# A change to a kernel

A Trainium2 kernel in raw Bass. Each change is traced through the code before it is run; then its result is given, and at the end why.

## The inputs

From the reference program:

~~~python
D_MODEL = 1024
BATCH = 1
SEQ = 512
DEPTH = 2
GRID_W = 64
CTX_LEN = 256
HEAD_DIM = 64
BLOCK = 128
EPS = 1e-6
ROPE_THETA = 10000.0
NEG_INF = -1e30
A_HEADS = 4
A_KV_HEADS = 2
WINDOW = 128
B_HEADS = 4
B_Q_RANK = 192
B_KV_RANK = 128
B_NOPE = 64
B_ROPE = 32
B_V = 64
C_HEADS = 4
C_QK = 32
C_V = 64
D_HEADS = 4
D_KV_HEADS = 2
N_EXPERTS = 16
CAPACITY_FACTOR = 2
D_EXPERT = 1024
A_COLS = A_HEADS * HEAD_DIM + 2 * A_KV_HEADS * HEAD_DIM
B_COLS = B_Q_RANK + B_KV_RANK + B_ROPE
C_COLS = 4 * C_HEADS * C_QK + C_HEADS * C_V
D_COLS = D_HEADS * HEAD_DIM + 2 * D_KV_HEADS * HEAD_DIM
IN_COLS = A_COLS + B_COLS + C_COLS + D_COLS
COL_SPLITS = (A_COLS, A_COLS + B_COLS, A_COLS + B_COLS + C_COLS)
MIX_WIDTH = A_HEADS * HEAD_DIM + B_HEADS * B_V + C_HEADS * C_V + D_HEADS * HEAD_DIM
kernel_name = "hybrid_parallel_heads_diffusion_block"
_drawn_inputs = setup_inputs
def setup_inputs(seed: int = 0) -> dict:
    key = jax.random.key(seed)
    ks = jax.random.split(key, 24)
    D, L = D_MODEL, DEPTH
    def nrm(i, shape, s):
        return jax.random.normal(ks[i], shape, jnp.float32) * s
    def gain(i, shape):
        return 1.0 + nrm(i, shape, 0.02)
    return {
        "x": nrm(0, (BATCH, SEQ, D), 1.0),
        "c": nrm(1, (BATCH, D), 1.0),
        "ctx": nrm(2, (BATCH, CTX_LEN, D), 1.0),
        "c_ctx": nrm(3, (D,), 1.0),
        "w_mod": nrm(4, (L, D, 6 * D), 0.5 * D ** -0.5),
        "b_mod": nrm(5, (L, 6 * D), 0.02),
        "g_attn": gain(6, (L, D)),
        "g_ffn": gain(7, (L, D)),
        "w_in": nrm(8, (L, D, IN_COLS), D ** -0.5),
        "a_sink": nrm(9, (L, A_HEADS), 0.5),
        "b_q_norm": gain(10, (L, B_Q_RANK)),
        "b_w_uq": nrm(11, (L, B_Q_RANK, B_HEADS * (B_NOPE + B_ROPE)), B_Q_RANK ** -0.5),
        "b_kv_norm": gain(12, (L, B_KV_RANK)),
        "b_w_ukv": nrm(13, (L, B_KV_RANK, B_HEADS * (B_NOPE + B_V)), B_KV_RANK ** -0.5),
        "c_lambda": nrm(14, (L, 4, C_QK), 0.1),
        "c_subln": gain(15, (L, C_V)),
        "d_q_norm": gain(16, (L, HEAD_DIM)),
        "d_k_norm": gain(17, (L, HEAD_DIM)),
        "w_out": nrm(18, (L, MIX_WIDTH, D), MIX_WIDTH ** -0.5),
        "w_router": nrm(19, (L, D, N_EXPERTS), D ** -0.5),
        "w_gate": nrm(20, (L, N_EXPERTS, D, D_EXPERT), D ** -0.5),
        "w_up": nrm(21, (L, N_EXPERTS, D, D_EXPERT), D ** -0.5),
        "w_down": nrm(22, (L, N_EXPERTS, D_EXPERT, D), D_EXPERT ** -0.5),
        "g_final": gain(23, (D,)),
    }
def setup_inputs(seed=0):
    import zlib
    import numpy as np
    out = dict(_drawn_inputs(seed))
    spreads = {}
    factors = {'g_attn': 8.0,
     'g_ffn': 5.832,
     'a_sink': 8.0,
     'b_q_norm': 8.0,
     'b_w_uq': 2.691,
     'b_kv_norm': 8.0,
     'c_lambda': 2.997,
     'c_subln': 8.0,
     'd_q_norm': 8.0,
     'd_k_norm': 8.0,
     'g_final': 2.905}
    for name, (base, spread) in spreads.items():
        noise = np.random.default_rng([zlib.crc32(name.encode()), seed]).standard_normal(out[name].shape)
        drawn = base * np.exp(spread * noise) if base else spread * noise
        out[name] = __import__('jax').numpy.asarray(drawn.astype(out[name].dtype))
    for name, factor in factors.items():
        out[name] = (out[name] * factor).astype(out[name].dtype)
    return out
~~~

## The kernel

This version passes the check below. Parts that the changes do not touch are left out, as marked.

~~~python
import math
from contextlib import ExitStack
import concourse.bass as bass
import numpy as np
from concourse import mybir
f32 = mybir.dt.float32
u32 = mybir.dt.uint32
ALU = mybir.AluOpType
ACT = mybir.ActivationFunctionType
AX = mybir.AxisListType
P = 128
D, L = 1024, 2
KD = D // P
CTX, LAT = 256, 512
TC, TL = CTX // P, LAT // P
TT = TC + TL
NTOK = CTX + LAT
EPS = 1e-6
NEG = -1e30
GRID_W = 64
HD = 64
B_NOPE, B_ROPE, B_QR, B_KVR = 64, 32, 192, 128
B_QK = B_NOPE + B_ROPE
C_QK = 32
IN_COLS = 2144
NE, FE = 16, 1024
# ... lines 27 to 34 stand in the diff
SCALE = [HD ** -0.5] * 4 + [B_QK ** -0.5] * 4 + [C_QK ** -0.5] * 8 + [HD ** -0.5] * 4
KTILE = [0] * 4 + [1, 2, 3, 4] + [5] * 4 + [6] * 4 + [7] * 4
LAST_SLOT = [0, 1, 2, 3, 4, 5, 6, 7, 9, 11, 13, 15, 16, 17, 18, 19]
# ... lines 38 to 57 left out
def attention_plan(tiles):
# ... lines 59 to 61 left out
    for s in range(n + LAG + 2):
        v = ready.get(s)
        i, at = divmod(s, SLOTS)
        jobs = []
        if at in QT_AT and i + 1 < len(tiles):
# ... lines 67 to 72 left out
        mult = None
        if v is not None or s >= n:
            mult, waiting = waiting, v
        plan.append((s if s < n else None, v, mult, jobs))
    last = len(tiles) - 1
# ... lines 78 to 84 left out
ACT_DONE = np.cumsum([uses_act(*s) for s in STEPS])
DVE_DONE = np.cumsum([uses_dve(*s) for s in STEPS])
def k_jobs(tau):
    out = []
    if 0 <= tau < NSTEP and SECTIONS[STEPS[tau][0]][0] in ("A", "C1", "D"):
        out.append(tau)
# ... lines 91 to 96 stand in the diff
    out = [("H", f) for f in range(KD)] + [("G", k) for k in range(KD)]
    return out + [("C", (t, h)) for h in range(2) for t in tiles]
def stage_of(st):
# ... lines 100 to 107 left out
def backbone_program(nc, A, out):
    ctx = ExitStack()
    with ctx:
        def sb(name, cols, dt=f32, rows=P):
            return ctx.enter_context(nc.sbuf_tensor(name, [rows, cols], dt))
        def sem(name):
            return ctx.enter_context(nc.semaphore(name))
        def view(tensor, p0, n, col, *dims):
            w = tensor.shape[1]
            return bass.AP(tensor, p0 * w + col, [[w, n], *[list(d) for d in dims]])
        X = sb("X", TT * D)
        ident = sb("ident", P)
        iota = sb("iota", LAT)
        mask = sb("mask", 2 * P)
        modrow = sb("modrow", L * 3 * 512)
        modcol = sb("modcol", L * 96)
        eff = sb("eff", L * 32)
        gtb = sb("gtb", 2 * D)
# ... lines 126 to 128 left out
        gcol = sb("gcol", L * 16)
# ... lines 130 to 133 left out
        wrt = sb("wrt", L * KD * NE)
# ... lines 135 to 137 left out
        scm = sb("scm", KD * 32)
# ... lines 139 to 149 left out
        ar = sb("arena", AR)
        LAMP = 22528
        M_RING = 6144
        FIN, FJ = 4096, 2048
        XN, HT0, WIN, PX = 0, 17664, 23808, 32000
        JUNK, T1, T2, T0 = PX, PX + 1024, PX + 1408, PX + 1792
        T1, T2, T0 = PX + 1024, PX + 1536, PX + 2048
        KN = PX + 2560
        BN = PX + 3328
        KR = PX + 3648
        CQT, CKVT = PX + 3744, PX + 4000
# ... lines 161 to 166 stand in the diff
        SW = (384, 256)
        RSTAGES = (2, 3)
        def places(l):
            at, p = RSTAGES[l] * QUAD * SLOT, {}
            for name, cols in (("XST", KD * SW[l]), ("HID", SW[l] // P * D), ("HIDT", KD * SW[l]), ("XG", SW[l] // P * D),
# ... lines 172 to 175 left out
            at = RSTAGES[l] * QUAD * SLOT
# ... lines 177 to 194 left out
        def bank(b, p0=0, n=P, col=0, w=512):
            t, c = BANKS[b]
            return t[p0:p0 + n, c + col:c + col + w]
        def bankv(b, p0, n, col, *dims):
            t, c = BANKS[b]
            return view(t, p0, n, c + col, *dims)
        s_const, s_x, s_bm = sem("consts_loaded"), sem("tokens_loaded"), sem("bias_loaded")
        s_bm0 = sem("bias_cleared")
        s_mused, s_scm, s_mrow, s_mT, s_mcol = (sem(n) for n in (
            "mod_slots_used", "silu_ready", "mod_row_ready", "mod_transposed", "mod_columns_ready"))
# ... lines 205 to 210 stand in the diff
        s_fin = sem("final_ready")
# ... lines 212 to 218 stand in the diff
            z.update(once)
        s_w = [sem(f"ring_slot{i}") for i in range(12)]
        def slot_filled(l, q, st, e):
# ... lines 222 to 227 left out
        NCONST = 7 + 12 * L
        rows = nc.dram_tensor("normed_rows", (NTOK, D), f32).ap()
        FP = [places(l) for l in range(L)]
        gfin = ar[:, XN:XN + D]
        @block.sync
# ... lines 233 to 238 stand in the diff
            load(iota[:, :], A["iota"], s_const)
            load(mask[:, :], A["mask"], s_const)
            load(rope[:, :], A["rope"], s_const)
            load(sinkn[:, :], A["a_sink"].rearrange("l h -> (l h)").partition_broadcast(P), s_const)
            for l in range(L):
                for h in range(4):
                    load(gD[:, l * 384 + h * 64:l * 384 + h * 64 + 64], A["d_q_norm"][l, :].partition_broadcast(P), s_const)
                for h in range(2):
                    load(gD[:, l * 384 + 256 + h * 64:l * 384 + 320 + h * 64], A["d_k_norm"][l, :].partition_broadcast(P), s_const)
                load(gC[:, l * 64:l * 64 + 64], A["c_subln"][l, :].partition_broadcast(P), s_const)
                load(gcol[:, l * 16:l * 16 + 8], A["g_attn"][l, :].rearrange("(k p) -> p k", p=P), s_const, True)
                load(gcol[:, l * 16 + 8:l * 16 + 16], A["g_ffn"][l, :].rearrange("(k p) -> p k", p=P), s_const, True)
# ... lines 251 to 276 stand in the diff
                    sp.wait_ge(Z[l - 1]["ffn_done"], l)
# ... lines 278 to 288 stand in the diff
                with sp.Fori(0, NQ) as q:
                    for st in range(12):
                        m, hf, kh = stage_of(st)
                        w = A[("w_gate", "w_up", "w_down")[m]][l]
                        sp.wait_ge(z["wused"], q * 12 + (st + 1))
# ... lines 294 to 298 left out
            sp.wait_ge(Z[L - 1]["ffn_done"], L)
            F = FP[L - 1]
            load(gfin, A["g_final"].partition_broadcast(P), s_x)
            for t in range(TL):
# ... lines 303 to 312 stand in the diff
                base = done
                with pool.Fori(0, n) as i:
                    pool.wait_ge(s_pin, i + (base + 1))
                    nc.gpsimd.tensor_tensor(pw[:, 8:16], pw[:, 0:8], pw[:, 16:24], ALU.pow).then_inc(s_pout, 1)
                done += n
            for l in range(L):
                z = Z[l]
                powers(1 + 2 * TT)
                pool.wait_ge(z["proj"], NSTEP)
# ... lines 322 to 324 left out
                pool.wait_ge(s_xd, 16 * (l * TT + len(TILES[l])))
                for q in range(NQ):
                    pool.wait_ge(z["want"], q + 1)
                    for i in range(nx):
                        c = 8 + q if i == 2 else 2 * q + i
                        nc.gpsimd.indirect_dma_start(
                            out=ar[:, F["XG"] + i * D:F["XG"] + (i + 1) * D], out_offset=None, in_=rows,
                            in_offset=bass.IndirectOffsetOnAxis(ap=LIU[:, c:c + 1], axis=0),
                            bounds_check=NTOK - 1).then_inc(z["xg"], 16)
            powers(1)
        @block.tensor
        def _(pe):
            def mm(o, lhsT, rhs, start=True, stop=True):
                return nc.tensor.matmul(o, lhsT, rhs, start=start, stop=stop)
# ... lines 339 to 382 stand in the diff
                        _, _, nq, ncol = SECTIONS[sec]
# ... lines 384 to 398 stand in the diff
                    if 0 <= b < TT:
                        pe.wait_ge(z["bn"], b + 1)
                        if b:
                            pe.wait_ge(z["btev"], b)
# ... lines 403 to 406 left out
                        tr(bank(5, col=256, w=P), ar[:, BN + 192:BN + 320]).then_inc(z["bt"], 1)
                    b = tau - 2
                    if 0 <= b < TT:
                        pe.wait_ge(z["btev"], b + 1)
                        if b:
                            pe.wait_ge(z["bsa"], b)
                            pe.wait_ge(z["bsd"], b)
# ... lines 414 to 420 left out
                        mm(bank(7), ar[:, CKVT:CKVT + P], wukv[:, :]).then_inc(z["bs"], 1)
                    for i in k_jobs(tau - 1):
                        n = K_ORDER.index(i)
                        name = SECTIONS[STEPS[i][0]][0]
                        pe.wait_ge(z["kn"], n + 1)
                        if n >= 2:
                            pe.wait_ge(z["kt"], n - 1)
# ... lines 428 to 434 left out
                        last.then_inc(z["kpe"], 1)
                tiles, mj = TILES[l], 0
                def job(kind, i, r):
# ... lines 438 to 441 left out
                    else:
                        pe.wait_ge(z["bsd"], TT)
                        pe.wait_ge(z["bsa"], TT)
# ... lines 445 to 463 left out
                    mj += 1
                pe.wait_ge(z["kt"], len(K_ORDER))
                pe.wait_ge(z["pact"], int(ACT_DONE[-1]))
# ... lines 467 to 475 stand in the diff
                            pe.wait_ge(z["P"], s - 1)
                        rows = 96 if 4 <= slot < 8 else P
                        qa = QT + i % 2 * SLOTS * P + slot * P
# ... lines 479 to 496 left out
                    if pv is not None:
# ... lines 498 to 502 left out
                        kt = keys_of(tiles[i], LAST_SLOT[u])
                        for n, k in enumerate(kt):
                            a, b = PT + pv % 2 * NTOK + n * P, VV + k * 768 + VCOL[u]
                            last = mm(psO[:, u % 4 * P:(u % 4 + 1) * P], ar[:, a:a + P], ar[:, b:b + P], n == 0, n == len(kt) - 1)
                        last.then_inc(z["O"], 1)
                    for j in jobs:
                        job(*j)
# ... lines 510 to 516 stand in the diff
                    t, g = tl[n // 2], n % 2
                    pe.wait_ge(z["fxn"], n // 2 + 1)
                    if n >= 4:
                        pe.wait_ge(z["fhtev"], n + 1)
                    for c in range(4):
                        a = F["XN2"] + (t - F["t0"]) * D + (4 * g + c) * P
# ... lines 523 to 528 stand in the diff
                    c0 -= F["t0"] * P
                    for k in range(KD):
                        last = mm(bank(s, 0, NE, 0, n), wrt[:, l * P + k * NE:l * P + (k + 1) * NE],
                                  ar[:, F["HT2"] + k * F["n"] + c0:F["HT2"] + k * F["n"] + c0 + n], k == 0, k == KD - 1)
# ... lines 533 to 536 left out
                last.then_inc(z["lt"], 1)
# ... lines 538 to 541 left out
                last.then_inc(z["at"], 1)
                for n in range(2):
                    pe.wait_ge(z["dup"], 2 * l + n + 1)
                    tr(bank(5 + n, 0, P, 0, 48), ar[0:48, F["DUP"] + n * P:F["DUP"] + n * P + P], 48).then_inc(z["dupT"], 1)
# ... lines 546 to 551 left out
                def read(q, n):
                    if JL[n][0] == "G":
                        pe.wait_ge(z["ja"], q * nact + (n - KD + 1 + KD))
# ... lines 555 to 579 left out
                def big(q, st):
                    m, hf, kh = stage_of(st)
                    b0 = 3 * (hf if m == 2 else m)
# ... lines 583 to 607 left out
                pe.wait_ge(z["ja"], KD)
                pe.sem_inc(z["want"], 1)
                def quad(q, final):
# ... lines 611 to 632 left out
                    if not final:
# ... lines 634 to 637 left out
                        pe.sem_inc(z["want"], 1)
# ... lines 639 to 665 left out
                pe.sem_inc(z["ffn_done"], 1)
        @block.scalar
        def _(act):
            def a_(o, i, f=ACT.Copy, **kw):
                return nc.scalar.activation(o, i, f, **kw)
            act.wait_ge(s_const, 16 * NCONST)
            a_(sc[:, :], sc[:, :], ACT.Silu).then_inc(s_silu, 1)
            act.wait_ge(s_lamx, 1)
            for l in range(L):
                a_(lam[:, l * 8 + 2:l * 8 + 4], lam[:, l * 8:l * 8 + 2], ACT.Exp).then_inc(s_lamx, 1)
# ... lines 676 to 699 stand in the diff
                for tau in range(NSTEP + 4):
# ... lines 701 to 707 stand in the diff
                        if name == "B":
                            if t:
                                act.wait_ge(z["bsq"], 2 * t if l == 0 else 2 * t - min(t, TC))
                            if not noq:
                                a_(ar[:, JUNK:JUNK + B_QR], bank(b, w=B_QR), ACT.Square, accum_out=ss[:, 6:7]).then_inc(z["bsq"], 1)
                            a_(ar[:, JUNK + 256:JUNK + 384], bank(b, col=B_QR, w=B_KVR), ACT.Square,
                               accum_out=ss[:, 7:8]).then_inc(z["bsq"], 1)
                            act.wait_ge(z["pdve"], t + 1)
                            act.sem_inc(z["pact"], 1)
                        elif name == "A":
                            last = a_(ar[:, v:v + P], bank(b, col=384, w=P))
                            if t < TC:
                                n = K_ORDER.index(tau)
                                act.wait_ge(z["kpe"], n - 1)
# ... lines 722 to 725 left out
                            last.then_inc(z["pact"], 1)
                            if t < TC:
                                act.wait_ge(z["pact"], int(ACT_DONE[tau]))
                                act.wait_ge(z["kn"], n)
                                act.sem_inc(z["kn"], 1)
                        elif name == "C1":
                            n = K_ORDER.index(tau)
                            act.wait_ge(z["kpe"], n - 1)
                            if not noq:
                                a_(ar[:, QN + t * QNW + QN_AT["C1"]:QN + t * QNW + QN_AT["C1"] + 256], bank(b, w=256))
                            a_(ar[:, KN + n % 2 * 384:KN + n % 2 * 384 + 256], bank(b, col=256, w=256)).then_inc(z["pact"], 1)
                            act.wait_ge(z["pact"], int(ACT_DONE[tau]))
                            act.wait_ge(z["kn"], n)
                            act.sem_inc(z["kn"], 1)
                        elif name == "C2":
                            a_(ar[:, v + 384:v + 640], bank(b, w=256)).then_inc(z["pact"], 1)
                        else:
                            a_(ar[:, v + 640:v + 768], bank(b, col=384, w=P))
                            q0 = 256 if noq else 0
                            if t:
                                act.wait_ge(z["dsq"], 2 * t)
                            a_(ar[:, SQ + q0:SQ + 384], bank(b, col=q0, w=384 - q0), ACT.Square).then_inc(z["dsq"], 1)
                            act.wait_ge(z["dsq"], 2 * t + 1)
                            act.sem_inc(z["pact"], 1)
                    b = tau - 1
                    if 0 <= b < TT:
                        act.wait_ge(z["bt"], b + 1)
                        if b:
                            act.wait_ge(z["bs"], b)
# ... lines 755 to 758 left out
                        a_(ar[:, CKVT:CKVT + P], bank(5, col=256, w=P), ACT.Identity,
                           scale=bgcol[:, l * 3 + 2:l * 3 + 3]).then_inc(z["btev"], 1)
                    b = tau - 2
                    if 0 <= b < TT:
                        n = K_ORDER.index(b)
                        act.wait_ge(z["bs"], b + 1)
                        if n >= 2:
                            act.wait_ge(z["kpe"], n - 1)
                        a_(view(ar, 0, P, KN + n % 2 * 384, (96, 4), (1, 64)), bankv(7, 0, P, 0, (128, 4), (1, 64)))
                        a_(view(ar, 0, P, VV + b * 768 + 128, (64, 4), (1, 64)), bankv(7, 0, P, 64, (128, 4), (1, 64))).then_inc(z["bsa"], 1)
                    for i in k_jobs(tau - 1):
                        n = K_ORDER.index(i)
                        sec, t = STEPS[i]
                        name = SECTIONS[sec][0]
                        kb = 3 + n % 2
                        act.wait_ge(z["kpe"], n + 1)
                        if name == "B":
                            last = a_(view(ar, 0, 96, KT + NTOK + t * P, (NTOK, 4), (1, P)), bankv(kb, 0, 96, 0, (P, 4), (1, P)))
                        elif name == "C1":
                            last = a_(view(ar, 0, P, KT + 5 * NTOK + t * P, (NTOK, 2), (1, P)), bankv(kb, 0, P, 0, (P, 2), (1, P)))
                        else:
                            k0 = KT + (0 if name == "A" else 7) * NTOK + t * P
# ... lines 781 to 786 stand in the diff
                        act.wait_ge(z["T"], v + 1)
                        if v >= 2:
                            act.wait_ge(z["O"], v - 1)
                        w = min(len(keys_of(tiles[i], LAST_SLOT[u])), 4) * P
                        a = PT + v % 2 * NTOK
                        a_(ar[:, a:a + w], psT[:, 0:w]).then_inc(z["PTa"], 1)
# ... lines 793 to 815 left out
                for n in range(4):
                    act.wait_ge(z["fht"], n + 1)
                    a_(gtb[:, n * 512:(n + 1) * 512], bank(n)).then_inc(z["fhtev"], 1)
                for n in range(len(tl) * 2):
                    t, g = tl[n // 2], n % 2
                    act.wait_ge(z["fht"], 4 + n + 1)
# ... lines 822 to 834 left out
                a_(ar[:, F["PRB"] + c0:F["PRB"] + TT * NE], ar[:, F["PRB"] + c0:F["PRB"] + TT * NE], ACT.Exp).then_inc(z["pe_ex"], 1)
# ... lines 836 to 838 left out
                def modulated(x, b):
# ... lines 840 to 845 left out
                    a_(ar[:, a:a + 256], bank(b, w=256), ACT.Identity, scale=eff[:, k:k + 1],
                       bias=modcol[:, m:m + 1]).then_inc(z["ja"], 1)
# ... lines 848 to 856 left out
                with act.Fori(0, NQ - 1) as q:
                    gated(q, 0)
                    gated(q, 1)
                    for x in range(KD):
                        act.wait_ge(z["jp"], q * NJ + (KD + x + 1))
# ... lines 862 to 864 left out
            for t in range(TL):
                act.wait_ge(Z[L - 1]["ffn_done"], L)
                if t:
                    act.wait_ge(s_fin0, t)
                a_(ar[:, FJ:FJ + D], X[:, (TC + t) * D:(TC + t + 1) * D], ACT.Square, accum_out=ss[:, t:t + 1]).then_inc(s_fin0, 1)
        @block.vector
        def _(dve):
# ... lines 872 to 874 left out
            def link(ins):
                chain[0] += 1
                ins.then_inc(s_dve, 1)
                dve.wait_ge(s_dve, chain[0])
            def rsqrt(sums, n, count):
                link(V.tensor_scalar(pw[:, 0:n], sums, 1.0 / count, EPS, ALU.mult, ALU.add))
                powers[0] += 1
                dve.sem_inc(s_pin, 1)
# ... lines 883 to 890 left out
            V.tensor_copy(view(scm, 0, P, 0, (1, 2), (32, KD)), view(sc, 0, P, 0, (KD, 2), (1, KD))).then_inc(s_scm, 1)
# ... lines 892 to 896 left out
            dve.sem_inc(s_lamx, 1)
            dve.wait_ge(s_lamx, 1 + L)
            for l in range(L):
                init = 0.8 - 0.6 * math.exp(-0.3 * l)
                link(V.tensor_tensor(lam[:, l * 8 + 4:l * 8 + 5], lam[:, l * 8 + 3:l * 8 + 4], lam[:, l * 8 + 2:l * 8 + 3], ALU.subtract))
                link(V.tensor_scalar(lam[:, l * 8 + 5:l * 8 + 6], lam[:, l * 8 + 4:l * 8 + 5], -init, None, ALU.add))
# ... lines 903 to 927 stand in the diff
                V.tensor_tensor(view(ar, 0, P, T1, (2 * half, heads), (half, 2), (1, half)),
                                src(0, (2 * half, heads), (half, 2), (1, half)),
                                view(rope, 0, P, c, (0, heads), (0, 2), (1, half)), ALU.mult)
# ... lines 931 to 934 left out
            for l in range(L):
                z = Z[l]
                dve.wait_ge(z["sq"], TT)
                rsqrt(ss[:, 0:TT], TT, D)
# ... lines 939 to 953 stand in the diff
                            dve.wait_ge(z["pact"], int(ACT_DONE[tau]))
                        def src(col, *dims, b=b):
                            return bankv(b, 0, P, col, *dims)
                        if name == "B":
                            dve.wait_ge(z["bsq"], 2 * (t + 1) if l == 0 else 2 * (t + 1) - min(t + 1, TC))
# ... lines 959 to 964 left out
                            if t:
                                dve.wait_ge(z["bt"], t)
# ... lines 967 to 969 left out
                            dve.sem_inc(z["bn"], 1)
# ... lines 971 to 976 left out
                            dve.sem_inc(z["pdve"], 1)
                        else:
# ... lines 979 to 982 left out
                            if name == "D":
                                q0 = 256 if noq else 0
                                hq = q0 // 64
                                dve.wait_ge(z["dsq"], 2 * t + 1)
# ... lines 987 to 989 left out
                                dve.sem_inc(z["dsq"], 1)
# ... lines 991 to 1000 left out
                            if n >= 2:
                                dve.wait_ge(z["kpe"], n - 1)
# ... lines 1003 to 1014 left out
                            dve.sem_inc(z["pdve"], 1)
                            if n:
                                dve.wait_ge(z["kn"], n)
                            dve.sem_inc(z["kn"], 1)
                    b = tau - 2
                    if 0 <= b < TT:
                        n = K_ORDER.index(b)
                        noq = l == L - 1 and b < TC
                        dve.wait_ge(z["bs"], b + 1)
# ... lines 1024 to 1032 left out
                        if n >= 2:
                            dve.wait_ge(z["kpe"], n - 1)
                        link(V.tensor_copy(view(ar, 0, P, KN + n % 2 * 384 + 64, (96, 4), (1, 32)),
                                           view(ar, 0, P, KR + b % 3 * 32, (0, 4), (1, 32))))
                        dve.sem_inc(z["bsd"], 1)
                        dve.wait_ge(z["bsa"], b + 1)
                        if n:
                            dve.wait_ge(z["kn"], n)
                        dve.sem_inc(z["kn"], 1)
                tiles, mj = TILES[l], 0
                dve.wait_ge(z["qz"], l + 1)
                def job(kind, i, r):
# ... lines 1045 to 1064 left out
                    else:
# ... lines 1066 to 1068 left out
                        V.tensor_tensor(X[:, x:x + 512], X[:, x:x + 512], bank(7), ALU.add).then_inc(z["me"], 1)
# ... lines 1070 to 1072 left out
                for s, v, pv, jobs in PLANS[l]:
                    if v is not None and 8 <= v % TURNS < 12:
# ... lines 1075 to 1083 left out
                        V.scalar_tensor_tensor(ar[:, a:a + n], ar[:, b:b + n], kk[:, 0:1], ar[:, a:a + n],
                                               ALU.mult, ALU.add).then_inc(z["mixed"], 1)
                    if s is not None:
                        i, slot = divmod(s, SLOTS)
                        par = i % 2 * SLOTS + slot
                        kt = keys_of(tiles[i], slot)
# ... lines 1090 to 1266 left out
def shape_constants():
    col = np.arange(P)
    before = np.where(col[None, :] >= col[:, None], 0.0, NEG)
    after = np.where(col[None, :] <= col[:, None], 0.0, NEG)
# ... lines 1271 to 1302 left out
~~~

## The check

Each version is built for the chip and then run in the instruction-level simulator with its race detector on. The run must end, and the outputs must be finite and agree with the reference within bounds. A version can fail by a data race, a semaphore race, a deadlock, NaN or inf, wrong values, a read of memory that it has not written, or a refusal by the build. The simulator fills memory that was never written with NaN and refuses most reads of bytes that still belong to an earlier tile.

## Change 1, to the kernel above

~~~diff
--- before.py
+++ after.py
@@ -27,8 +27,8 @@
 CAP_L, CAP_C = 2 * LAT // NE, 2 * CTX // NE
 QUAD = 4
 NQ = NE // QUAD
-SECTIONS = [("B", 512, B_QR, 352), ("A", 0, 256, 512), ("C1", 864, 256, 512),
-            ("C2", 1376, 0, 256), ("D", 1632, 256, 512)]
+SECTIONS = [("B", 512, B_QR, 352), ("A", 0, 256, 512), ("C2", 1376, 0, 256), ("C1", 864, 256, 512),
+            ("D", 1632, 256, 512)]
 STEPS = [(sec, t) for sec in range(len(SECTIONS)) for t in range(TT)]
 NSTEP = len(STEPS)
 SLOTS = 20
@@ -91,6 +91,12 @@
     if 0 <= tau - 2 < TT:
         out.append(tau - 2)
     return out
+MOD_CHUNKS = [(l, r, k) for l in range(L) for r in range(3) for k in range(KD)]
+MOD_AT = {(3 * g + i // 4, 2 * (i % 4) + 1): KD + g * KD + i for g in range(3 * L - 1) for i in range(KD)}
+MOD_STEP = {n: at for at, n in MOD_AT.items()}
+MOD_T_AT = {3 * g + 2: g + 1 for g in range(3 * L - 1)}
+MOD_ADD_AT = {3 * g + 1: g + 1 for g in range(3 * L - 1)}
+MOD_SLOTS = 3
 K_ORDER = [j for tau in range(NSTEP + 3) for j in k_jobs(tau)]
 def jobs_of_quad(with_ctx):
     tiles = list(range(TT)) if with_ctx else list(range(TC, TT))
@@ -161,6 +167,7 @@
         SQ = PX + 4128
         KT, VV, QN = 0, 6144, 10752
         QNW = 1152
+        MS1, MS2 = QN + 640, 5 * NTOK
         QN_AT = {"A": 0, "B": 256, "C1": 640, "D": 896}
         QT, WOUT, PB, PT, OS = 17664, 23808, 32000, 32000 + 3072, 22784
         RING, SLOT = 0, 2048
@@ -205,6 +212,7 @@
         s_silu = sem("silu_done")
         s_dve = sem("dve_chain")
         s_pin, s_pout = sem("pow_base_ready"), sem("pow_done")
+        s_eff = sem("gains_ready")
         s_lamx = sem("lambda_exponents")
         s_fin0 = sem("final_squares")
         s_out = sem("out_stored")
@@ -212,7 +220,7 @@
         s_xd = sem("rows_stored")
         def sems(l, names):
             return {n: sem(f"{n}_{l}") for n in names.split()}
-        Z = [sems(l, "sq xn ht htev gt gtev win0 win1 proj pact pdve dsq bsq bn bt btev bs bsa bsd kn kpe kt "
+        Z = [sems(l, "sq xn ht htev htevd gt gtev win0 win1 proj pact pdve dsq bsq bn bt btev bs bsa bsd kn kpe kt "
                      "S nb P mixed T PTa PTd O Og mj me fxn_sq fxn fht fhtev wused st jp ja jd silu prod y qd xg want gt0") for l in range(L)]
         once = {n: sem(n) for n in "wb wo qz lg lgev lt pe_ex prb at dup dupT ffn_done xready".split()}
         for z in Z:
@@ -233,6 +241,8 @@
         def _(sp):
             def load(dst, src, s, columns=False):
                 sp.dma_start(dst, src, allow_slow_non_contiguous=columns).then_inc(s, 16)
+            load(X[:, 0:TC * D].rearrange("p (t d) -> p t d", t=TC), A["ctx"][0].rearrange("(t p) d -> p t d", p=P), s_x)
+            load(X[:, TC * D:].rearrange("p (t d) -> p t d", t=TL), A["x"][0].rearrange("(t p) d -> p t d", p=P), s_x)
             load(sc[:, 0:KD], A["c"].rearrange("b (k p) -> p (b k)", p=P), s_const, True)
             load(sc[:, KD:2 * KD], A["c_ctx"].rearrange("(k p) -> p k", p=P), s_const, True)
             load(ident[:, :], A["ident"], s_const)
@@ -251,26 +261,33 @@
                 load(bgcol[0:96, l * 3:l * 3 + 2], A["b_q_norm"][l, :].rearrange("(k p) -> p k", p=96), s_const, True)
                 load(bgcol[:, l * 3 + 2:l * 3 + 3], A["b_kv_norm"][l, :].rearrange("(p k) -> p k", k=1), s_const, True)
                 load(ar[:, LAMP + l * 128:LAMP + l * 128 + 128], A["c_lambda"][l].rearrange("a b -> (a b)").partition_broadcast(P), s_const)
+            def mod_chunk(n):
+                l, r, k = MOD_CHUNKS[n]
+                w = A["w_mod"][l, k * P:(k + 1) * P, r * 2048:(r + 1) * 2048]
+                if n < KD:
+                    load(ar[:, M_RING + n * SLOT:M_RING + (n + 1) * SLOT], w, s_w[n])
+                    return
+                i = (n - KD) % MOD_SLOTS
+                if n - KD >= MOD_SLOTS:
+                    sp.wait_ge(s_mused, n - MOD_SLOTS + 1)
+                elif i == 0:
+                    sp.wait_ge(s_mused, 1)
+                else:
+                    sp.wait_ge(s_mused, KD) if i == 1 else sp.wait_ge(Z[0]["ht"], 2 * TT)
+                if i == 0:
+                    load(gtb[:, :], w, s_w[n % 8])
+                elif i == 1:
+                    load(view(ar, 0, P, MS1, (QNW, 4), (1, 512)), w.rearrange("p (j n) -> p j n", j=4), s_w[n % 8])
+                else:
+                    load(ar[:, MS2:MS2 + SLOT], w, s_w[n % 8])
+            for n in range(KD):
+                mod_chunk(n)
             sp.wait_ge(s_bm0, 1)
             for j in range(4):
                 for s in range(2):
-                    load(view(ar, 32 * j + s, 1, PX, (1536, L), (512, 3), (1, 512)),
+                    load(view(modrow, 32 * j + s, 1, 0, (1536, L), (512, 3), (1, 512)),
                          A["b_mod"].rearrange("l (r j n) -> j l r n", r=3, j=4)[j:j + 1], s_bm)
-            def mod_chunk(n):
-                l, r, k = n // 24, n // 8 % 3, n % 8
-                if n >= 8:
-                    sp.wait_ge(s_mused, n - 7)
-                load(ar[:, M_RING + (n % 8) * SLOT:M_RING + (n % 8 + 1) * SLOT],
-                     A["w_mod"][l, k * P:(k + 1) * P, r * 2048:(r + 1) * 2048], s_w[n % 8])
-            for n in range(8):
-                mod_chunk(n)
-            load(X[:, 0:TC * D].rearrange("p (t d) -> p t d", t=TC), A["ctx"][0].rearrange("(t p) d -> p t d", p=P), s_x)
-            load(X[:, TC * D:].rearrange("p (t d) -> p t d", t=TL), A["x"][0].rearrange("(t p) d -> p t d", p=P), s_x)
-            for l in range(L):
-                load(wrt[:, l * P:(l + 1) * P].rearrange("p (k e) -> p k e", k=KD),
-                     A["w_router"][l].rearrange("(k p) e -> p k e", p=P), s_x)
-            for n in range(8, 48):
-                mod_chunk(n)
+            mod_next = [KD]
             for l in range(L):
                 z = Z[l]
                 if l:
@@ -278,11 +295,22 @@
                 load(wuq[0:96, :].rearrange("p (k n) -> p k n", k=2), A["b_w_uq"][l].rearrange("(k p) n -> p k n", p=96), z["wb"])
                 load(wukv[:, :], A["b_w_ukv"][l], z["wb"])
                 for sec, (_, c0, _, nc_) in enumerate(SECTIONS):
+                    while l == 0 and mod_next[0] < len(MOD_CHUNKS):
+                        n = mod_next[0]
+                        if sec < 2 or (n - MOD_SLOTS >= KD and MOD_STEP[n - MOD_SLOTS][0] >= (sec - 1) * TT):
+                            break
+                        mod_chunk(n)
+                        mod_next[0] += 1
                     if sec >= 2:
                         sp.wait_ge(z["proj"], (sec - 1) * TT)
                     at = WIN + sec % 2 * 4096
                     load(ar[:, at:at + KD * nc_].rearrange("p (k n) -> p k n", k=KD),
                          A["w_in"][l, :, c0:c0 + nc_].rearrange("(k p) n -> p k n", p=P), z[f"win{sec % 2}"])
+                if l == 0:
+                    assert mod_next[0] == len(MOD_CHUNKS)
+                    for k in range(L):
+                        load(wrt[:, k * P:(k + 1) * P].rearrange("p (k e) -> p k e", k=KD),
+                             A["w_router"][k].rearrange("(k p) e -> p k e", p=P), s_x)
                 sp.wait_ge(z["proj"], NSTEP)
                 load(ar[:, WOUT:WOUT + KD * D].rearrange("p (k n) -> p k n", k=KD),
                      A["w_out"][l].rearrange("(k p) n -> p k n", p=P), z["wo"])
@@ -303,10 +331,11 @@
                 sp.wait_ge(s_fin, t + 1)
                 load(out[0, t * P:(t + 1) * P, :], ar[:, FIN + t * D:FIN + (t + 1) * D], s_out)
             sp.wait_ge(s_out, 16 * TL)
+        PBANKS = (2, 3)
         POWS = [1 + 2 * TT + len(TILES[l]) + 1 for l in range(L)]
         @block.gpsimd
         def _(pool):
-            nc.gpsimd.memset(ar[:, PX:PX + L * 1536], 0.0).then_inc(s_bm0, 1)
+            nc.gpsimd.memset(modrow[:, :], 0.0).then_inc(s_bm0, 1)
             done = 0
             def powers(n):
                 nonlocal done
@@ -339,44 +368,49 @@
             def tr(o, in_, n=P):
                 return nc.tensor.transpose(o, in_, ident[0:n, 0:n])
             pe.wait_ge(s_scm, 1)
-            for n in range(48):
-                l, r, k = n // 24, n // 8 % 3, n % 8
+            def mod_mult(n):
                 pe.wait_ge(s_w[n % 8], 16 * (n // 8 + 1))
+                k = n % 8
+                if k == 0 and n:
+                    pe.wait_ge(s_mcol, n // 8)
                 for j in range(4):
-                    a = M_RING + (n % 8) * SLOT + j * 512
-                    last = mm(bank(l * 3 + r, 32 * j, 32), scm[:, k * 32:(k + 1) * 32], ar[:, a:a + 512], k == 0, k == 7)
+                    if n < KD:
+                        rhs = ar[:, M_RING + n * SLOT + j * 512:M_RING + n * SLOT + (j + 1) * 512]
+                    else:
+                        i = (n - KD) % MOD_SLOTS
+                        t, a = ((gtb, j * 512), (ar, MS1 + j * QNW), (ar, MS2 + j * 512))[i]
+                        rhs = t[:, a:a + 512]
+                    last = mm(bank(2, 32 * j, 32), scm[:, k * 32:(k + 1) * 32], rhs, k == 0, k == 7)
                 last.then_inc(s_mused, 1)
-            for n in range(6):
-                pe.wait_ge(s_mrow, n + 1)
-                if n >= 2:
-                    pe.wait_ge(s_mcol, n - 1)
+            def mod_transpose(g):
+                pe.wait_ge(s_mrow, g + 1)
                 for t in range(4):
-                    last = tr(bank(6 + n % 2, col=t * P, w=P), modrow[:, n * 512 + t * P:n * 512 + (t + 1) * P])
+                    last = tr(bank(2, col=t * P, w=P), modrow[:, g * 512 + t * P:g * 512 + (t + 1) * P])
                 last.then_inc(s_mT, 1)
+            for n in range(KD):
+                mod_mult(n)
             for l in range(L):
                 z = Z[l]
-                def gates(sec, got, sent, b0, before=()):
+                def gates(sec, sent, banks):
                     for n in range(4):
                         s, jj = n // 2, n % 2
-                        for w in before:
-                            w()
                         j = 2 * (sec % 2) + jj
-                        mm(bank(b0 + n), view(ident, 0, P, 32 * j + s, (0, P)),
+                        mm(bank(banks[n]), view(ident, 0, P, 32 * j + s, (0, P)),
                            modrow[:, l * 1536 + sec // 2 * 512:l * 1536 + sec // 2 * 512 + 512]).then_inc(z[sent], 1)
-                if l == 0:
-                    pe.wait_ge(s_mcol, 6)
-                gates(2, "gtev", "gt", 4)
                 for n in range(TT * 2):
                     t, g = n // 2, n % 2
+                    if l == 0 and n == 4:
+                        mod_transpose(0)
                     pe.wait_ge(z["xn"], t + 1)
                     if n >= 4:
-                        pe.wait_ge(z["htev"], n - 3)
+                        pe.wait_ge(z["htev" if g == 0 else "htevd"], t - 1)
                     for c in range(4):
                         a = XN + t * D + (4 * g + c) * P
-                        last = tr(bank(n % 4, col=c * P, w=P), ar[:, a:a + P])
+                        last = tr(bank(4 + n % 4, col=c * P, w=P), ar[:, a:a + P])
                     last.then_inc(z["ht"], 1)
-                pe.wait_ge(z["htev"], TT * 2)
-                pe.wait_ge(z["gtev"], 4)
+                pe.wait_ge(z["htev"], TT)
+                pe.wait_ge(z["htevd"], TT)
+                NB = PBANKS[l]
                 for tau in range(NSTEP + 4):
                     if tau < NSTEP:
                         sec, t = STEPS[tau]
@@ -384,15 +418,19 @@
                         skip = nq if (l == L - 1 and t < TC) else 0
                         if t == 0:
                             pe.wait_ge(z[f"win{sec % 2}"], 16 * (sec // 2 + 1))
-                        if tau >= 3:
-                            if ACT_DONE[tau - 3]:
-                                pe.wait_ge(z["pact"], int(ACT_DONE[tau - 3]))
-                            if DVE_DONE[tau - 3]:
-                                pe.wait_ge(z["pdve"], int(DVE_DONE[tau - 3]))
+                        if tau >= NB:
+                            if ACT_DONE[tau - NB]:
+                                pe.wait_ge(z["pact"], int(ACT_DONE[tau - NB]))
+                            if DVE_DONE[tau - NB]:
+                                pe.wait_ge(z["pdve"], int(DVE_DONE[tau - NB]))
                         for k in range(KD):
                             a = WIN + sec % 2 * 4096 + k * ncol
                             h = HT0 + k * NTOK + t * P
-                            last = mm(bank(tau % 3, col=skip, w=ncol - skip), ar[:, h:h + P], ar[:, a + skip:a + ncol],
+                            if l == 0 and (tau, k) in MOD_AT:
+                                mod_mult(MOD_AT[tau, k])
+                            if l == 0 and k == 4 and tau in MOD_T_AT:
+                                mod_transpose(MOD_T_AT[tau])
+                            last = mm(bank(tau % NB, col=skip, w=ncol - skip), ar[:, h:h + P], ar[:, a + skip:a + ncol],
                                       k == 0, k == KD - 1)
                         last.then_inc(z["proj"], 1)
                     b = tau - 1
@@ -467,9 +505,12 @@
                 pe.wait_ge(z["pdve"], int(DVE_DONE[-1]))
                 for r in range(3):
                     job("Q", 0, r)
+                gates(2, "gt", (4, 5, 6, 3))
                 for s, v, pv, jobs in PLANS[l]:
                     if s is not None:
                         i, slot = divmod(s, SLOTS)
+                        if s == 1:
+                            pe.wait_ge(z["gtev"], 4)
                         if slot == 0:
                             pe.wait_ge(z["me"], 3 if i == 0 else 7 * i - 1)
                         if s >= 2:
@@ -510,7 +551,7 @@
                 pe.wait_ge(z["me"], mj)
                 pe.sem_inc(z["wused"], RSTAGES[l])
                 F = FP[l]
-                gates(5, "", "fht", 0)
+                gates(5, "fht", (0, 1, 2, 3))
                 pe.wait_ge(z["fhtev"], 4)
                 tl = TILES[l]
                 for n in range(len(tl) * 2):
@@ -523,6 +564,8 @@
                         last = tr(bank(n % 4, col=c * P, w=P), ar[:, a:a + P])
                     last.then_inc(z["fht"], 1)
                 pe.wait_ge(z["fhtev"], 4 + 2 * len(tl))
+                if l == 0:
+                    pe.wait_ge(s_x, 16 * 4)
                 streams = [0, 1] if l == 0 else [0]
                 for s in streams:
                     c0, n = ((CTX, LAT), (0, CTX))[s]
@@ -676,24 +719,21 @@
             for l in range(L):
                 z = Z[l]
                 if l == 0:
-                    act.wait_ge(s_x, 16 * 4)
+                    act.wait_ge(s_x, 16 * 2)
                 else:
                     act.wait_ge(Z[l - 1]["ffn_done"], l)
-                act.wait_ge(s_mrow, 6)
                 for t in range(TT):
                     if t:
                         act.wait_ge(z["sq"], t)
                     a_(ar[:, JUNK:JUNK + D], X[:, t * D:(t + 1) * D], ACT.Square, accum_out=ss[:, t:t + 1]).then_inc(z["sq"], 1)
-                for n in range(TT * 2):
-                    t, g = n // 2, n % 2
-                    if n == 0:
-                        act.wait_ge(s_mcol, 7)
-                    act.wait_ge(z["ht"], n + 1)
+                for t in range(TT):
+                    if t == 0:
+                        act.wait_ge(s_eff, 1 + l)
+                    act.wait_ge(z["ht"], 2 * t + 1)
                     s = 0 if t >= TC else 1
-                    for c in range(4):
-                        k = 4 * g + c
+                    for k in range(4):
                         h = HT0 + k * NTOK + t * P
-                        last = a_(ar[:, h:h + P], bank(n % 4, col=c * P, w=P), ACT.Identity,
+                        last = a_(ar[:, h:h + P], bank(4 + 2 * (t % 2), col=k * P, w=P), ACT.Identity,
                                   scale=eff[:, l * 32 + s * 8 + k:l * 32 + s * 8 + k + 1],
                                   bias=modcol[:, l * 96 + s * 8 + k:l * 96 + s * 8 + k + 1])
                     last.then_inc(z["htev"], 1)
@@ -701,7 +741,7 @@
                     if tau < NSTEP and uses_act(*STEPS[tau]):
                         sec, t = STEPS[tau]
                         name = SECTIONS[sec][0]
-                        b = tau % 3
+                        b = tau % PBANKS[l]
                         noq = l == L - 1 and t < TC
                         act.wait_ge(z["proj"], tau + 1)
                         v = VV + t * 768
@@ -781,6 +821,9 @@
                             last = a_(ar[:, k0:k0 + P], bank(kb, w=P))
                         last.then_inc(z["kt"], 1)
                 tiles = TILES[l]
+                for n, b in enumerate((4, 5, 6, 3)):
+                    act.wait_ge(z["gt"], n + 1)
+                    a_(gtb[:, n * 512:(n + 1) * 512], bank(b)).then_inc(z["gtev"], 1)
                 for s, v, pv, jobs in PLANS[l]:
                     if v is not None:
                         i, u = divmod(v, TURNS)
@@ -903,25 +946,26 @@
                 link(V.tensor_scalar(gC[:, l * 64:l * 64 + 64], gC[:, l * 64:l * 64 + 64], 1 - init, None, ALU.mult))
                 link(V.tensor_copy(view(sink, 0, P, l * 8, (2, 2), (1, 2)), view(sinkn, 0, P, l * 4, (1, 2), (2, 2))))
                 link(V.tensor_scalar(sink[:, l * 8 + 4:l * 8 + 8], sink[:, l * 8:l * 8 + 4], -1.0, None, ALU.mult))
-            dve.wait_ge(s_bm, 16 * 8)
-            for n in range(6):
-                dve.wait_ge(s_mused, 8 * (n + 1))
-                V.tensor_tensor(modrow[:, n * 512:(n + 1) * 512], bank(n), ar[:, PX + n * 512:PX + (n + 1) * 512],
+            def mod_rows(g):
+                dve.wait_ge(s_bm, 16 * 8)
+                dve.wait_ge(s_mused, KD * (g + 1))
+                V.tensor_tensor(modrow[:, g * 512:(g + 1) * 512], modrow[:, g * 512:(g + 1) * 512], bank(2),
                                 ALU.add).then_inc(s_mrow, 1)
-            for n in range(6):
-                l, r = n // 3, n % 3
-                dve.wait_ge(s_mT, n + 1)
+            def mod_columns(g):
+                l, r = divmod(g, 3)
+                dve.wait_ge(s_mT, g + 1)
                 for s in range(2):
                     last = V.tensor_copy(view(modcol, 0, P, l * 96 + 2 * r * 16 + s * 8, (16, 2), (4, 2), (1, 4)),
-                                         bankv(6 + n % 2, 0, P, s, (64, 2), (32, 2), (P, 4)))
+                                         bankv(2, 0, P, s, (64, 2), (32, 2), (P, 4)))
                 last.then_inc(s_mcol, 1)
-            dve.wait_ge(s_mcol, 6)
-            for l in range(L):
-                for f in range(2):
-                    last = V.scalar_tensor_tensor(view(eff, 0, P, l * 32 + f * 16, (8, 2), (1, 8)),
-                                                  view(modcol, 0, P, l * 96 + (1 + 3 * f) * 16, (8, 2), (1, 8)), 1.0,
-                                                  view(gcol, 0, P, l * 16 + f * 8, (0, 2), (1, 8)), ALU.add, ALU.mult)
-            last.then_inc(s_mcol, 1)
+                if r != 1:
+                    f = r // 2
+                    dve.wait_ge(s_mcol, g + 1)
+                    link(V.scalar_tensor_tensor(view(eff, 0, P, l * 32 + f * 16, (8, 2), (1, 8)),
+                                                view(modcol, 0, P, l * 96 + (1 + 3 * f) * 16, (8, 2), (1, 8)), 1.0,
+                                                view(gcol, 0, P, l * 16 + f * 8, (0, 2), (1, 8)), ALU.add, ALU.mult))
+                    if f == 0:
+                        dve.sem_inc(s_eff, 1)
             def rot(src, srcw, half, heads, lt):
                 c = lt * 48 + (0 if half == 32 else 32)
                 w = TL * 48
@@ -939,15 +983,28 @@
                 for t in range(TT):
                     V.tensor_scalar(ar[:, XN + t * D:XN + (t + 1) * D], X[:, t * D:(t + 1) * D], pwr[:, t:t + 1], None,
                                     ALU.mult).then_inc(z["xn"], 1)
-                for n in range(4):
-                    dve.wait_ge(z["gt"], n + 1)
-                    V.tensor_copy(gtb[:, n * 512:(n + 1) * 512], bank(4 + n)).then_inc(z["gtev"], 1)
+                if l == 0:
+                    mod_rows(0)
+                    mod_columns(0)
+                for t in range(TT):
+                    dve.wait_ge(z["ht"], 2 * t + 2)
+                    s = 0 if t >= TC else 1
+                    for k in range(4, 8):
+                        h = HT0 + k * NTOK + t * P
+                        last = V.tensor_scalar(ar[:, h:h + P], bank(5 + 2 * (t % 2), col=(k - 4) * P, w=P),
+                                               eff[:, l * 32 + s * 8 + k:l * 32 + s * 8 + k + 1],
+                                               modcol[:, l * 96 + s * 8 + k:l * 96 + s * 8 + k + 1], ALU.mult, ALU.add)
+                    last.then_inc(z["htevd"], 1)
                 dve.wait_ge(z["ht"], 2 * TT)
                 for tau in range(NSTEP + 4):
+                    if l == 0 and tau in MOD_ADD_AT:
+                        mod_rows(MOD_ADD_AT[tau])
+                    if l == 0 and tau in MOD_T_AT:
+                        mod_columns(MOD_T_AT[tau])
                     if tau < NSTEP and uses_dve(*STEPS[tau]):
                         sec, t = STEPS[tau]
                         name = SECTIONS[sec][0]
-                        b, lt = tau % 3, t - TC
+                        b, lt = tau % PBANKS[l], t - TC
                         noq = l == L - 1 and t < TC
                         dve.wait_ge(z["proj"], tau + 1)
                         if name == "A":
~~~

### Trace

1. Hunks in order.
- `SECTIONS`: C2 becomes steps 12–17, C1 steps 18–23.
- `MOD_*` tables place chunks 8–47 at (tau, k).
- `MS1` = 11392, `MS2` = 3840.
- New semaphores `s_eff`, `htevd`.
- The X loads on `s_x` come first.
- `mod_chunk` streams through `gtb`, `MS1`, `MS2`; `b_mod` lands in `modrow`.
- Chunk loads go between `w_in` loads; the `wrt` loads move later.
- `PBANKS`; the memset targets `modrow`.
- PE: `mod_mult` and `mod_transpose` on bank 2, ht transposes on banks 4–7.
- Projection banks `tau % NB`.
- `gates(2)` moves before attention, banks 4, 5, 6, 3.
- `gates(5)` signature.
- PE waits `s_x` ≥ 64.
- ACT waits `s_x` ≥ 32 and `s_eff`, and evacuates k 0–3.
- ACT bank index.
- ACT fills `gtb`.
- DVE `mod_rows`, `mod_columns`.
- DVE evacuates k 4–7; its `gtb` copy is removed.

2. Schedule. Chunk n = 8+8g+i runs at tau = 3g + i//4: chunks 8–15 at tau 0–1, 24–31 at 6–7, 40–47 at 12–13. Rows g+1 are added at tau 3g+1 and transposed at 3g+2, the last at 14.

3. Does SP block a `w_in` load that PE needs? Sections 0 and 1 break at once.
- At sec 2 the break needs `MOD_STEP[n-3][0] >= 6`, so n−3 = 24 and chunks 8–26 go out. Chunk 26 waits `s_mused` ≥ 24, met at tau 4 with `win0` only.
- At sec 3 chunks 27–42 go out. Chunk 42 waits for 40, met at tau 10 with `win1`, already loaded.
- At sec 4 chunks 43–47 go out. Chunk 47 waits for 45, met at tau 13 in section 2, loaded earlier.

The counter ends at 48, so the assert holds.

4. Slot reuse. For n ≥ 11, `wait_ge(s_mused, n - MOD_SLOTS + 1)` means chunk n−3, the previous user of the slot, is consumed. The Trainium skill, "TensorE: Matmul & The Clock Gate", states that matmuls finish in program order, so the increment on the fourth covers all four. Chunk 9 lands inside `M_RING` (6144–22527) and waits for 8. Chunk 10 lands at 3840–5887 inside `XN` and waits `ht` ≥ 12, the last reader. Chunk 8 writes `gtb`, with no earlier access printed.

5. Can two loads meet one `s_w` wait? The Trainium skill, "DMA: Bandwidth & Descriptors", warns that two DMAs in flight on one semaphore can fill each other's count. Chunk 8 on `s_w[0]` is issued after `s_mused` ≥ 1, chunk 9 after 8, chunk 10 after `ht`, and chunk 47 after 45; each follows PE's wait for chunk n−8. Slots 0–7 still receive six loads each, so the later ring counts are unchanged.

6. Do `MS1` and `MS2` meet live data? `MS1` covers columns 640–1151 of QN tiles 0–3, the C1 and D areas; A starts at 0 and B holds 256–639. `MS2` covers KT tiles 5, 6 and part of 7, from C1 and D; B ends at 768 + 4·768 = 3840. The first such write is at step 18 behind `wait_ge(z["proj"], tau + 1)`, after the last read at tau 13.

7. Bank 2. Each group starts with `k == 0` per 32-partition quadrant. The Trainium skill, "PSUM — Partial Sum Buffer", states that a start clears only its own bank and quadrants, so the open projection groups in banks 0 and 1 are untouched. The chain per group is `s_mused` ≥ 8(g+1), DVE add, `s_mrow`, transposes, `s_mT`, copies, `s_mcol`, then `pe.wait_ge(s_mcol, n // 8)`: 1 for chunk 8, 5 for chunk 40. After g = 5, DVE itself waits `s_mcol` ≥ 6 before later `pdve` increments, which PE awaits before attention and layer 1.

8. `modrow`. The memset writes all 3072 columns, `s_bm0` orders the eight bias loads, and `mod_rows` waits `s_bm` ≥ 128. The add has one PSUM input. The sum is bias plus product, as before. The dropped `act.wait_ge(s_mrow, 6)` guarded the bias at `PX` = `JUNK`, which no longer holds it.

9. The ht phase. PE trip n = 2t+g writes bank 4 + n%4: 4, 5 for t = 0, then 6, 7 for t = 1, and 7 for n = 11. ACT reads `4 + 2 * (t % 2)` after `ht` ≥ 2t+1; DVE reads `5 + 2 * (t % 2)` after 2t+2. The banks differ. Reuse at t = 2 waits for 1 and at t = 5 for 4, which is tile t−2 done. At n = 4 PE waits `s_mrow` ≥ 1, which DVE gives after six `xn` steps that need nothing from PE; `s_mT`, `s_mcol`, `s_eff` follow with no cycle. DVE's pointer scalars `eff` and `modcol` are behind `link` and `wait_ge(s_mcol, g + 1)`. `HT0` (17664 up) overlaps ring slots 5–7, read by PE before any `ht`. DVE's k = 6 (22272–23039) covers `LAMP`; its reads are left out and precede `sem_inc(s_lamx, 1)`.

10. Cycles in the tau loop? DVE at tau 1 waits `s_mused` ≥ 16, given in PE's projection at tau 1. PE at tau 2 waits `pact`/`pdve` of step 0 and `s_mrow` ≥ 2. PE at tau 3 waits `s_mcol` ≥ 2, from the head of DVE's tau 2. Every PE wait points to an earlier tau of DVE, and the pattern repeats to tau 14. With NB = 2, bank tau%2 is rewritten after both readers of tau−2. `s_eff` reaches 2 at g = 3, matching `1 + l`.

11. Swapped sections. C1 jobs take n = 12–17 and D 18–23. Step 20 (n = 14) waits `kpe` ≥ 13, the job of step 18, run by PE at tau 19. Step 24 waits 17, from tau 23. The `win` counts follow `sec // 2 + 1`. `uses_act` and `uses_dve` are left out.

12. `s_x`. The `wrt` loads are issued after `proj` ≥ 18, downstream of ACT's wait for 32, so only the two X loads meet it. The `gfin` load follows `ffn_done` ≥ L, after PE's wait for 64.

13. `gates(2)`. Banks 3 and 4 are free by `kt` ≥ `len(K_ORDER)`, bank 5 because the last `btev` precedes that `kt` on ACT. It reads rows g = 1 and 4, for which PE waited on `s_mrow`. ACT writes `gtb` after `gt`, later than chunk 47's read. `pe.wait_ge(z["gtev"], 4)` at s = 1 replaces the removed wait. The bank of the Q jobs, the earlier users of bank 6, the score bank of s = 0 and the readers of `gtb` are left out.

14. Space. No tensor is added. The printed semaphores total 100 + 13 + 12 + 19 = 144, below the 256 on the core, of which some are reserved.

15. Weighing. No printed line yields a fault. The riskiest new access is chunk 10 into `MS2` over `XN` and KT, closed by `sp.wait_ge(Z[0]["ht"], 2 * TT)` at the start and by the move of C1 to step 18 at the end. The remaining exposure is a race around the moved `gates(2)` in omitted lines. The version is expected to pass.

Verdict before the run: it passes the check (chance of passing: 77 in 100).

### Result

The version passed the check.

## Why change 1 passed

A near version failed with a semaphore race:

~~~text
SemaphoreRace: PE (I-691) waits for semaphore $232 ring_slot0 >= 16, which can be met by SP (I-85) (incremented it to 16) and also by SP (I-106) (incremented it to 32): on hardware the wait may pass after either.
~~~

From that version to this one:

~~~diff
--- before.py
+++ after.py
@@ -271,5 +271,7 @@
                 if n - KD >= MOD_SLOTS:
                     sp.wait_ge(s_mused, n - MOD_SLOTS + 1)
-                elif i:
+                elif i == 0:
+                    sp.wait_ge(s_mused, 1)
+                else:
                     sp.wait_ge(s_mused, KD) if i == 1 else sp.wait_ge(Z[0]["ht"], 2 * TT)
                 if i == 0:
@@ -563,4 +565,6 @@
                     last.then_inc(z["fht"], 1)
                 pe.wait_ge(z["fhtev"], 4 + 2 * len(tl))
+                if l == 0:
+                    pe.wait_ge(s_x, 16 * 4)
                 streams = [0, 1] if l == 0 else [0]
                 for s in streams:
~~~

The most fragile point is the first reuse of `s_w[0]`. Chunk 0 loads into `M_RING` and chunk 8 into `gtb`, and both increment `s_w[n % 8]` = `s_w[0]` by 16. PE's first `mod_mult` waits `16 * (n // 8 + 1)` = 16 on it.

Chunk 8 has a destination that no earlier chunk uses, so no buffer reuse calls for a wait. The near version had none: `elif i:` skipped i = 0. Its message names `ring_slot0 >= 16`, met by SP (I-85) at 16 and SP (I-106) at 32, likely chunks 0 and 8. The message refuses a wait that two unordered increments can meet. The Trainium skill, "DMA: Bandwidth & Descriptors", agrees: with two DMAs in flight on one semaphore, the later one's engine completions can fill the count before the earlier data has landed.

`sp.wait_ge(s_mused, 1)` closes it: `s_mused` reaches 1 only when chunk 0's matmuls complete, and they follow PE's wait. Chunk 9 waits for `KD` = 8, chunk 10 for `ht` ≥ 12, and chunk n ≥ 11 for n − 2, each later than PE's wait for chunk n − 8. In the earlier kernel `sp.wait_ge(s_mused, n - 7)` gave this protection for every n ≥ 8. The pass is a simulator result; the chip was not run.

The trace in hindsight. Step 5 decided it: it found chunk 8 on `s_w[0]` held behind `s_mused` ≥ 1. The last step ranked chunk 10 into `MS2` as riskiest, while the near version's run points at chunk 8's semaphore, which step 5 had closed.

Steps 9 (`LAMP` reads), 11 (`uses_act`, `uses_dve`) and 13 (banks around the moved `gates(2)`, readers of `gtb`) rested on left-out lines. The pass settles those doubts for the simulator's race detector only.

To carry over. When a change reroutes streamed DMA loads to new buffers but keeps their completion semaphores, check each reuse of a semaphore separately from the reuse of the buffer: where the consumer waits for the earlier load's count alone, not for the total of both, the later load's increment must be ordered after the consumer's wait for the earlier load or after the earlier load's own increment, even when its destination is free.
